# A change to a kernel

A Trainium2 kernel in raw Bass. Each change is traced through the code before it is run; then its result is given, and at the end why.

## The inputs

From the reference program:

~~~python
D_MODEL = 2048
BATCH = 1
SEQ = 512
DEPTH = 1
HEAD_DIM = 128
MOBA_HEADS = 8
MOBA_WIDTH = MOBA_HEADS * HEAD_DIM
MOBA_BLOCK = 256
MOBA_TOPK = 3
MOBA_QROWS = 128
ROPE_THETA = 500000.0
ROPE_DIM = HEAD_DIM // 4
DN_HEADS = 8
DN_KEY_DIM = 128
DN_VAL_DIM = 128
DN_QK_WIDTH = DN_HEADS * DN_KEY_DIM
DN_V_WIDTH = DN_HEADS * DN_VAL_DIM
DN_CONV_WIDTH = 4
DN_CHUNK = 64
MOE_GROUPS = 4
MOE_EXPERTS_PER_GROUP = 8
MOE_EXPERTS = MOE_GROUPS * MOE_EXPERTS_PER_GROUP
MOE_TOPK = 2
MOE_FF = 512
MOE_ROWS = 128
NORM_EPS = 1e-6
N_MOD = 6
IN_SPLITS = (MOBA_WIDTH, MOBA_WIDTH, MOBA_WIDTH, 2 * DN_QK_WIDTH + DN_V_WIDTH, DN_V_WIDTH,
             DN_HEADS, DN_HEADS, D_MODEL, D_MODEL)
IN_WIDTH = 3 * MOBA_WIDTH + 2 * DN_QK_WIDTH + 2 * DN_V_WIDTH + 2 * DN_HEADS + 2 * D_MODEL
kernel_name = "hybrid_moba_gdn_hmoe_block"
~~~

The reference program's inputs, by name, type and shape:

~~~text
x: float32 [1, 512, 2048]
c: float32 [1, 2048]
positions: int32 [1, 512]
w_ada: float32 [1, 2048, 12288]
b_ada: float32 [1, 12288]
norm_mix_pre: float32 [1, 2048]
norm_mix_post: float32 [1, 2048]
norm_ffn_pre: float32 [1, 2048]
norm_ffn_post: float32 [1, 2048]
w_in: float32 [1, 2048, 11280]
conv_w: float32 [1, 4, 3072]
dn_a_log: float32 [1, 8]
dn_dt_bias: float32 [1, 8]
dn_out_norm: float32 [1, 128]
w_branch_moba: float32 [1, 1024, 2048]
w_branch_delta: float32 [1, 1024, 2048]
w_out: float32 [1, 2048, 2048]
router_group_w: float32 [1, 2048, 4]
router_group_b: float32 [1, 4]
router_expert_w: float32 [1, 2048, 32]
router_expert_b: float32 [1, 32]
expert_w_gate: float32 [1, 32, 2048, 512]
expert_w_up: float32 [1, 32, 2048, 512]
expert_w_down: float32 [1, 32, 512, 2048]
~~~

## The kernel

This version passes the check below. Parts that the changes do not touch are left out, as marked.

~~~python
from contextlib import ExitStack, contextmanager
import numpy as np
import concourse.bass as bass
from concourse import mybir
F32 = mybir.dt.float32
F32R = mybir.dt.float32r
I32 = mybir.dt.int32
ALU = mybir.AluOpType
ACT = mybir.ActivationFunctionType
AX = mybir.AxisListType.X
P = 128
SEQ = 512
D = 2048
ND = D // P
NT = SEQ // P
HD = 128
HEADS = 8
WIDTH = HEADS * HD
# ... lines 19 to 21 left out
CHUNK = 64
CONV = 4
GROUPS, PER_GROUP = 4, 8
EXPERTS = GROUPS * PER_GROUP
# ... lines 26 to 29 left out
COLS = 512
# ... lines 31 to 43 left out
(C_ID, C_ONES, C_CUM, C_TAIL, C_DEC, C_CAUSAL, C_RANK, C_ROT, C_LEV) = (0, 1, 2, 3, 4, 5, 6, 7, 8)
N_CONST = C_LEV + len(LEVELS)
def shape_constants():
# ... lines 47 to 61 left out
    planes = np.ascontiguousarray(c.transpose(1, 0, 2))
# ... lines 63 to 68 left out
    return planes, small
class Chain:
    def __init__(self, eng, sem):
        self.eng, self.sem, self.base, self.off = eng, sem, 0, 0
    def do(self, ins):
# ... lines 74 to 81 stand in the diff
    @contextmanager
    def loop(self, n, per):
        base, off = self.base, self.off
        with self.eng.Fori(0, n) as i:
            self.base, self.off = i * per + (base + off), 0
            yield i
            assert self.off == per, f"this loop signals {self.off} times a turn"
        self.base, self.off = base, off + n * per
class Carve:
    def __init__(self, *areas):
        self.areas = [[x, 0] for x in areas]
    def take(self, shape):
        n = int(np.prod(shape[1:]))
        for area in self.areas:
            x, at = area
            if at + n <= x.shape[1]:
                area[1] += n
                part = x[:, at:at + n]
                if len(shape) == 3:
# ... lines 101 to 106 stand in the diff
        starts = {}
        def sb(name, shape, dt=F32):
            starts[name] = -(-nc.sbuf_base // 32) * 32
            return ctx.enter_context(nc.sbuf_tensor(name, shape, dt))
# ... lines 111 to 114 left out
        proj_t = dram("proj_t", [18, NT, P, SEQ])
        proj_n = dram("proj_n", [NT, P, 4 * COLS])
        mod_rows = dram("mod_rows", [16, COLS])
        T_QA, T_KA, T_DN, T_GA, T_GB = 0, 2, 4, 10, 14
        planes = sb("planes", [P, N_CONST, P])
        small = sb("small", [P, 64])
        half_pi = sb("half_pi", [P, 1])
        eps = sb("eps", [P, 1])
# ... lines 123 to 125 left out
        conv_col = sb("conv_col", [P, CONV * 3 * HEADS])
# ... lines 127 to 135 left out
        area = sb("area", [P, 2 * ND, SEQ])
        area_r = rounded("area", [P, 2 * ND, SEQ])
        u_hi, u_lo = area_r[:, 0:ND, :], area_r[:, ND:2 * ND, :]
        area_1, area_2 = area[:, 0:ND, :], area[:, ND:2 * ND, :]
        stage = sb("stage", [P, 4, COLS])
        acc = sb("acc", [P, 2, COLS])
        x_all = sb("x_all", [P, NT, D])
# ... lines 143 to 158 left out
        ps = [ctx.enter_context(nc.psum_tensor(f"ps{i}", [P, 512], F32)) for i in range(8)]
        ident = planes[:, C_ID, :]
        ones = planes[:, C_ONES, :]
# ... lines 162 to 178 left out
        s_ev_a = sem("s_ev_a")
        s_ev_v = sem("s_ev_v")
# ... lines 181 to 187 left out
        s_dve = sem("s_dve")
        s_pool = sem("s_pool")
# ... lines 190 to 193 left out
        yb_t = dram("yb_t", [HEADS, P, SEQ])
        dtb_row = sb("dtb_row", [P, HEADS])
        alog_row = sb("alog_row", [P, HEADS])
        og_row = sb("og_row", [P, HD])
        dec_in = sb("dec_in", [P, 4, NT, HEADS])
        g_nat = sb("g_nat", [P, NT, HEADS])
        beta = sb("beta", [P, NT, HEADS])
        gcum = sb("gcum", [P, NT, HEADS])
# ... lines 202 to 231 stand in the diff
        s_conv = sem("s_conv")
        s_sig = sem("s_sig")
        s_silu = sem("s_silu")
        s_sq = sem("s_sq")
        s_ss = sem("s_ss")
        s_nroot = sem("s_nroot")
        s_unit = sem("s_unit")
        s_gb = sem("s_gb")
        s_gbc = sem("s_gbc")
        s_bbc = sem("s_bbc")
        s_eg = sem("s_eg")
        s_darg = sem("s_darg")
        s_dec = sem("s_dec")
        s_kb = sem("s_kb")
        s_gram = sem("s_gram")
        s_knat = sem("s_knat")
        s_vnat = sem("s_vnat")
        s_nt = sem("s_nt")
        s_qkt = sem("s_qkt")
        s_first = sem("s_first")
        s_kfac = sem("s_kfac")
        s_vb = sem("s_vb")
        s_inv1 = sem("s_inv1")
        s_inv1_out = sem("s_inv1_out")
        s_clev = sem("s_clev")
        s_xm = sem("s_xm")
        s_xc = sem("s_xc")
        s_corr = sem("s_corr")
        s_inv = sem("s_inv")
        s_uw = sem("s_uw")
        s_u = sem("s_u")
        s_w = sem("s_w")
        s_ws = sem("s_ws")
        s_vn = sem("s_vn")
        s_sd = sem("s_sd")
        s_state = sem("s_state")
        s_osq = sem("s_osq")
        s_oms = sem("s_oms")
        s_oroot = sem("s_oroot")
        s_zsig = sem("s_zsig")
        s_on = sem("s_on")
        s_ot = sem("s_ot")
        s_ot_out = sem("s_ot_out")
# ... lines 275 to 281 stand in the diff
            return x[:, :, bass.ds(h, 1)].broadcast_to([P, NT, HD])
        def plane(c):
            return planes[:, c:c + 1, :].broadcast_to([P, NT, P])
        PARTS = [
            (IN_DN, T_DN, 4, False, 12), (IN_DN + 4 * COLS, T_DN + 4, 2, False, None),
# ... lines 287 to 291 left out
        SCALE = HD ** -0.5
        at = Carve(area_1.rearrange("p a b -> p (a b)"), area_2.rearrange("p a b -> p (a b)"))
# ... lines 294 to 315 left out
        N_IN = sum(p[2] for p in PARTS)
# ... lines 317 to 341 left out
        NR = GROUPS + EXPERTS
# ... lines 343 to 444 left out
        def _(sp):
# ... lines 446 to 463 left out
            for col0, row0, n, natural, ada0 in PARTS:
                with sp.Fori(0, n) as c:
# ... lines 466 to 469 left out
                    if ada0 is not None:
                        for s in range(4):
# ... lines 472 to 474 left out
                            sp.dma_start(ada_ring[s].rearrange("p (t n) -> p t n", t=4),
                                         w_ada_v[:, 4 * s:4 * s + 4, bass.ds((c + ada0) * COLS, COLS)]).then_inc(s_ada_slot[s], 16)
# ... lines 477 to 482 left out
            def merge_slot(c, s):
                sp.wait_ge(s_used, (c + N_IN) * 4 + (s + 1))
                sp.dma_start(raw[s][:, :].rearrange("p (t n) -> p t n", t=4),
                             (w_moba, w_delta)[s // 2][:, 4 * (s % 2):4 * (s % 2) + 4, bass.ds(c * COLS, COLS)]).then_inc(s_slot[s], 16)
            for s in range(4):
# ... lines 488 to 493 stand in the diff
            with sp.Fori(0, HEADS // 2) as i:
                for par in range(2):
                    sp.wait_ge(s_av, i * 2 + (par + 1))
                    for dst, first in ((at_q[par], T_QA * 4), (at_k[par], T_KA * 4)):
                        sp.dma_start(dst, tq[bass.ds(i * 2 + (par + first), 1)].rearrange("a p n -> (a p) n")).then_inc(s_at_in[par], 16)
                    sp.dma_start(at_v[par], proj_n[:, :, bass.ds((i * 2 + par) * HD, HD)].rearrange("b p n -> p b n")).then_inc(s_at_in[par], 16)
            sp.wait_ge(s_ya, 16 * HEADS)
            sp.dma_start(area_2[:, 0:HEADS, :], ya_t.rearrange("h p n -> p h n")).then_inc(s_yl, 16)
            sp.dma_start(area_2[:, HEADS:2 * HEADS, :], yb_t.rearrange("h p n -> p h n")).then_inc(s_yl, 16)
            with sp.Fori(1, 4) as c:
# ... lines 504 to 561 left out
        def _(pool):
            done = ada_done = 0
            for col0, row0, n, natural, ada0 in PARTS:
                with pool.Fori(0, n) as c:
                    for b in range(4):
                        pool.wait_ge((s_ev_a, s_ev_v)[b // 2], (c + done) * 2 + (b % 2 + 3))
                        dst = (proj_n[b, :, bass.ds((c + row0) * COLS, COLS)] if natural else
                               proj_t[bass.ds(c + row0, 1), b].rearrange("a p n -> (a p) n"))
                        pool.dma_start(dst,
                                     stage[:, b, :]).then_inc(s_stored[b], 16)
                    if ada0 is not None:
                        pool.wait_ge(s_row, c + (ada_done + 2))
                        pool.dma_start(mod_rows[bass.ds(c + (ada0 - N_ADA1), 1), :], row_out[:, 0, :]).then_inc(s_row_out, 16)
                done += n
                if ada0 is not None:
                    ada_done += n
            for b in range(4):
                pool.wait_ge(s_stored[b], 16 * done)
# ... lines 580 to 603 stand in the diff
                pool.dma_start(ya_t[bass.ds(h, 1)].rearrange("a p n -> (a p) n"), at_o).then_inc(s_ya, 16)
            tg = proj_t.rearrange("c b p n -> (c b) p n")
            with pool.Fori(0, 4) as c:
                for b in range(4):
                    pool.wait_ge(s_merged, c * 4 + (b + 3))
                    for k, first in enumerate((T_GA * 4, T_GB * 4)):
                        pool.dma_start(gate_in[:, (b % 2) * 2 + k, :],
                                       tg[bass.ds(c * 4 + (b + first), 1)].rearrange("a p n -> (a p) n")).then_inc(s_gate[b % 2], 16)
# ... lines 612 to 673 left out
        def _(pe):
# ... lines 675 to 706 left out
            for col0, row0, n, natural, ada0 in PARTS:
                with pe.Fori(0, n) as c:
                    for s in range(4):
                        pe.wait_ge(s_lo, (c + done) * 4 + (s + 1))
                        for b in range(4):
                            if s == 0:
                                pe.wait_ge((s_ev_a, s_ev_v)[b // 2], (c + done) * 2 + (b % 2 + 1))
                            for t in range(4):
# ... lines 715 to 723 left out
                                else:
                                    mm = split3(pe, ps[b][:, :], hi[s % 2][:, part], w_lo[:, part],
# ... lines 726 to 737 left out
            for t in range(NT):
                pe.matmul(ps[5][:, t * HEADS:(t + 1) * HEADS], planes[:, C_CUM, :], g_nat[:, t, :], start=True, stop=True)
                mm = pe.matmul(ps[5][:, (NT + t) * HEADS:(NT + t + 1) * HEADS], planes[:, C_TAIL, :], g_nat[:, t, :], start=True, stop=True)
            mm.then_inc(s_prep_pe, 1)
            def per_tile(bank, lhs, rhs):
                for t in range(NT):
                    c = slice(t * P, (t + 1) * P)
                    mm = pe.matmul(bank[:, c], lhs[:, c], rhs if rhs.shape[1] == P else rhs[:, c], start=True, stop=True)
                return mm
            def per_tile_t(bank, x):
                for t in range(NT):
# ... lines 749 to 839 stand in the diff
                    h = i * 2 + par
                    pe.wait_ge(s_at_in[par], i * 48 + 48)
                    pe.wait_ge(s_pt_out, h * NT)
                    pe.nop(nofuse=True)
                    pe.matmul(ps[4][0:ROPE, :], planes[0:ROPE, C_ROT, 0:ROPE], at_q[par][0:ROPE, :], start=True, stop=True).then_inc(s_rot, 1)
                    pe.matmul(ps[5][0:ROPE, :], planes[0:ROPE, C_ROT, 0:ROPE], at_k[par][0:ROPE, :], start=True, stop=True).then_inc(s_rot, 1)
                    pe.wait_ge(s_roped, h * 2 + 2)
                    pe.wait_ge(s_av_out, h)
                    for m in range(NT):
                        pe.matmul(ps[m][:, 0:(m + 1) * P], at_q[par][:, m * P:(m + 1) * P], at_k[par][:, 0:(m + 1) * P],
# ... lines 850 to 855 left out
                    for k in range(NT):
                        pe.wait_ge(s_pt_out, h * NT + (k + 1))
                        mm = pe.matmul(ps[0][:, k * P:SEQ], at_v[par][:, k, :], prob_t[:, k, k * P:SEQ],
# ... lines 859 to 966 left out
        def _(act):
# ... lines 968 to 1007 left out
            for col0, row0, n, natural, ada0 in PARTS:
                with act.Fori(0, n) as c:
# ... lines 1010 to 1015 left out
                    if ada0 is not None:
                        act.wait_ge(s_mod, c + (N_ADA1 + ada_done + 1))
                        act.wait_ge(s_row_out, (c + ada_done) * 16)
                        act.copy(row_out[:, 0, :], ps[7][0:1, :]).then_inc(s_row, 1)
# ... lines 1020 to 1023 left out
            ch.link(act.activation(dec_in[:, 1, :, :], dec_in[:, 2, :, :], ACT.Exp))
            ch.link(act.activation(alog_row[:, :], alog_row[:, :], ACT.Exp))
            act.activation(dec_in[:, 2, :, :], dec_in[:, 1, :, :], ACT.Ln, bias=planes[:, C_ONES, 0:1]).then_inc(s_prep_a, 1)
            act.activation(beta[:, :, :], ba[:, :, 0:HEADS], ACT.Sigmoid).then_inc(s_prep_a, 1)
            act.wait_ge(s_prep_pe, 3)
            sums = ps[5][:, 0:2 * NT * HEADS].rearrange("p (a t h) -> p a t h", a=2, t=NT)
# ... lines 1030 to 1066 stand in the diff
                    act.wait_ge(s_pt, h)
                    act.activation(prob[:, m, 0:(m + 1) * P], ps[m][:, 0:(m + 1) * P], ACT.Exp, scale=SCALE,
                                   bias=at_max[:, m:m + 1], accum_out=at_sum[:, m:m + 1]).then_inc(s_exp, 1)
                act.wait_ge(s_pt, h + 1)
                for k in range(NT):
                    act.copy(prob_t[:, k, k * P:SEQ], ps[4 + k][:, k * P:SEQ]).then_inc(s_pt_out, 1)
                act.wait_ge(s_av, h + 3)
                act.wait_ge(s_ya, h * 16)
                act.copy(at_o, ps[0][:, :]).then_inc(s_av_out, 1)
# ... lines 1076 to 1154 left out
        def _(dve):
# ... lines 1156 to 1236 left out
            ch.link(dve.tensor_tensor(dec_in[:, 0, :, :], ba[:, :, HEADS:2 * HEADS],
                                      dtb_row[:, :].rearrange("p (a h) -> p a h", a=1).broadcast_to([P, NT, HEADS]), ALU.add))
            ch.link(dve.tensor_scalar(dec_in[:, 1, :, :], dec_in[:, 0, :, :], -1.0, None, ALU.mult))
            dve.tensor_tensor(dec_in[:, 2, :, :], dec_in[:, 0, :, :], dec_in[:, 1, :, :], ALU.min).then_inc(s_prep_v, 1)
            dve.wait_ge(s_prep_a, 8)
            ch.link(dve.scalar_tensor_tensor(dec_in[:, 3, :, :], dec_in[:, 0, :, :], 0.0, dec_in[:, 2, :, :], ALU.max, ALU.add))
            ch.link(dve.tensor_scalar(dec_in[:, 3, :, :], dec_in[:, 3, :, :], -1.0, None, ALU.mult))
            dve.tensor_tensor(g_nat[:, :, :], dec_in[:, 3, :, :],
# ... lines 1245 to 1336 stand in the diff
                    for n, x in enumerate((at_q[par], at_k[par])):
                        dve.wait_ge(s_rot, h * 2 + (n + 1))
                        ch.link(dve.tensor_tensor(rot[0:ROPE, :], ps[4 + n][0:ROPE, :], sin_t[:, :], ALU.mult))
                        if n == 0:
# ... lines 1341 to 1544 left out
    planes, small = shape_constants()
# ... lines 1546 to 1556 left out
~~~

## The check

Each version is built for the chip and then run in the instruction-level simulator with its race detector on. The run must end, and the outputs must be finite and agree with the reference within bounds. A version can fail by a data race, a semaphore race, a deadlock, NaN or inf, wrong values, a read of memory that it has not written, or a refusal by the build. The simulator fills memory that was never written with NaN and refuses most reads of bytes that still belong to an earlier tile.

## Change 1, to the kernel above

~~~diff
--- before.py
+++ after.py
@@ -74,8 +74,8 @@
         ins.then_inc(self.sem, 1)
         self.off += 1
         return ins
-    def sync(self):
-        self.eng.wait_ge(self.sem, self.base + self.off)
+    def sync(self, but=0):
+        self.eng.wait_ge(self.sem, self.base + (self.off - but))
     def link(self, ins):
         self.do(ins)
         self.sync()
@@ -101,6 +101,34 @@
                     part = part.rearrange("p (a b) -> p a b", a=shape[1])
                 return part
         raise ValueError("the areas are full")
+def count(i, k, n, par):
+    return i * (2 * k) + (2 * n + par + 1)
+class DeltaHead:
+    def __init__(self, mem, banks, xin, z_in):
+        self.tb, self.sb, self.xb = banks
+        self.xin = xin
+        self.z_in = z_in
+        self.cv = mem.take([P, 3, SEQ])
+        self.kb = mem.take([P, SEQ])
+        self.e_g = mem.take([P, SEQ])
+        self.q_dec = mem.take([P, SEQ])
+        self.dec = mem.take([P, SEQ])
+        self.n_t = mem.take([P, SEQ])
+        self.qk_t = mem.take([P, SEQ])
+        self.k_bg = mem.take([P, NT, HD])
+        self.k_tail = mem.take([P, NT, HD])
+        self.v_b = mem.take([P, NT, HD])
+        self.inv = mem.take([P, SEQ])
+        self.inv_t = mem.take([P, SEQ])
+        self.state = mem.take([P, HD])
+        self.v_new = mem.take([P, HD])
+        self.g_last = mem.take([P, SEQ // CHUNK])
+        self.o_ms = mem.take([P, NT])
+        self.sq = mem.take([P, 2, SEQ])
+        self.w_t, self.u_sol, self.x_sb = self.e_g, self.kb, self.dec
+        self.z_sig = self.k_bg
+        self.c_lev = [self.cv[:, 1, :], self.cv[:, 2, :]]
+        self.o_out = self.cv[:, 0, :]
 def build(nc, a, out, dram):
     ctx = ExitStack()
     with ctx:
@@ -202,30 +230,12 @@
         tail = sb("tail", [P, NT, HEADS])
         beta_g = sb("beta_g", [P, NT, HEADS])
         PAD = CONV - 1
-        dn = Carve(area_1.rearrange("p a b -> p (a b)"), area_2.rearrange("p a b -> p (a b)"))
-        xin = dn.take([P, 3, PAD + SEQ])
-        cv = dn.take([P, 3, SEQ])
-        kb = dn.take([P, SEQ])
-        e_g = dn.take([P, SEQ])
-        q_dec = dn.take([P, SEQ])
-        dec = dn.take([P, SEQ])
-        n_t = dn.take([P, SEQ])
-        qk_t = dn.take([P, SEQ])
-        k_bg = dn.take([P, NT, HD])
-        k_tail = dn.take([P, NT, HD])
-        v_b = dn.take([P, NT, HD])
-        inv = dn.take([P, SEQ])
-        inv_t = dn.take([P, SEQ])
-        z_in = dn.take([P, NT, HD])
-        state = dn.take([P, HD])
-        v_new = dn.take([P, HD])
-        g_last = dn.take([P, SEQ // CHUNK])
-        o_ms = dn.take([P, NT])
-        w_t, u_sol, x_sb = e_g, kb, dec
-        sq = dn.take([P, 2, SEQ])
-        z_sig = k_bg
-        c_lev = [cv[:, 1, :], cv[:, 2, :]]
-        o_sb = cv[:, 0, :]
+        dn = Carve(area_1.rearrange("p a b -> p (a b)"), area_2.rearrange("p a b -> p (a b)"),
+                   x_all[:, :, :].rearrange("p a b -> p (a b)"))
+        dn_xin = [dn.take([P, 3, PAD + SEQ]) for _ in range(2)]
+        dn_z = [dn.take([P, NT, HD]) for _ in range(2)]
+        dn_heads = [DeltaHead(dn, banks, dn_xin[par], dn_z[par])
+                    for par, banks in enumerate(((ps[4], ps[5], ps[6]), (ps[0], ps[1], ps[7])))]
         s_rows = sem("s_rows")
         s_dn_in = sem("s_dn_in")
         s_dn_z = sem("s_dn_z")
@@ -275,7 +285,6 @@
         s_yb = sem("s_yb")
         NL = len(LEVELS) - 1
         NC = SEQ // CHUNK
-        TB, SB_, XB = ps[4], ps[5], ps[6]
         def tiles(x):
             return x.rearrange("p (t c) -> p t c", t=NT)
         def column(x, h):
@@ -488,6 +497,16 @@
                 merge_slot(0, s)
             for b in range(4):
                 sp.wait_ge(s_stored[b], 16 * N_IN)
+            sp.wait_ge(s_pool, 1)
+            blocks = proj_t.rearrange("c b p n -> (c b) p n")[T_DN * 4:(T_DN + 6) * 4].rearrange("(j h) p n -> h p j n", j=3)
+            with sp.Fori(0, HEADS // 2) as i:
+                sp.wait_ge(s_silu, i * 6)
+                for par in range(2):
+                    sp.dma_start(dn_xin[par][:, :, PAD:PAD + SEQ],
+                                 blocks[bass.ds(i * 2 + par, 1)].rearrange("a p j n -> (a p) j n")).then_inc(s_dn_in, 16)
+                sp.wait_ge(s_on, i * 2)
+                for par in range(2):
+                    sp.dma_start(dn_z[par], proj_n[:, :, bass.ds((i * 2 + par) * HD + WIDTH, HD)].rearrange("b p n -> p b n")).then_inc(s_dn_z, 16)
             sp.wait_ge(s_ot_out, HEADS)
             sp.wait_ge(s_yb, 16 * HEADS)
             tq = proj_t.rearrange("c b p n -> (c b) p n")
@@ -580,24 +599,22 @@
             pool.dma_start(dtb_row[:, :], a["dn_dt_bias"].broadcast_to([P, HEADS])).then_inc(s_rows, 16)
             pool.dma_start(alog_row[:, :], a["dn_a_log"].broadcast_to([P, HEADS])).then_inc(s_rows, 16)
             pool.dma_start(og_row[:, :], a["dn_out_norm"].broadcast_to([P, HD])).then_inc(s_rows, 16)
-            pool.memset(xin[:, :, 0:PAD], 0.0).then_inc(s_pool, 1)
-            pool.wait_ge(s_pool, 1)
-            blocks = proj_t.rearrange("c b p n -> (c b) p n")[T_DN * 4:(T_DN + 6) * 4].rearrange("(j h) p n -> h p j n", j=3)
-            with pool.Fori(0, HEADS) as h:
-                pool.wait_ge(s_unit, h * 2)
-                pool.dma_start(xin[:, :, PAD:PAD + SEQ], blocks[bass.ds(h, 1)].rearrange("a p j n -> (a p) j n")).then_inc(s_dn_in, 16)
-                pool.wait_ge(s_on, h)
-                pool.dma_start(z_in[:, :, :], proj_n[:, :, bass.ds(h * HD + WIDTH, HD)].rearrange("b p n -> p b n")).then_inc(s_dn_z, 16)
+            for par in range(2):
+                ins = pool.memset(dn_xin[par][:, :, 0:PAD], 0.0)
+            ins.then_inc(s_pool, 1)
+            with pool.Fori(0, HEADS // 2) as i:
                 for n in range(NL):
-                    if n == 0:
-                        pool.wait_ge(s_vnat, h + 1)
-                        pool.wait_ge(s_gram, h * 2 + 2)
-                        pool.wait_ge(s_nt, h + 1)
-                    if n >= 2:
-                        pool.wait_ge(s_xm, h * NL + (n - 1))
-                    pool.tensor_tensor(tiles(c_lev[n % 2]), tiles(n_t[:, :]), plane(C_LEV + 1 + n), ALU.mult).then_inc(s_clev, 1)
-                pool.wait_ge(s_ot_out, h + 1)
-                pool.dma_start(yb_t[bass.ds(h, 1)].rearrange("a p n -> (a p) n"), o_sb).then_inc(s_yb, 16)
+                    for par, d in enumerate(dn_heads):
+                        if n == 0:
+                            pool.wait_ge(s_vnat, count(i, 1, 0, par))
+                            pool.wait_ge(s_gram, count(i, 2, 1, par))
+                            pool.wait_ge(s_nt, count(i, 1, 0, par))
+                        if n >= 2:
+                            pool.wait_ge(s_xm, count(i, NL, n - 2, par))
+                        pool.tensor_tensor(tiles(d.c_lev[n % 2]), tiles(d.n_t), plane(C_LEV + 1 + n), ALU.mult).then_inc(s_clev, 1)
+                for par, d in enumerate(dn_heads):
+                    pool.wait_ge(s_ot_out, count(i, 1, 0, par))
+                    pool.dma_start(yb_t[bass.ds(i * 2 + par, 1)].rearrange("a p n -> (a p) n"), d.o_out).then_inc(s_yb, 16)
             pool.wait_ge(s_yb, 16 * HEADS)
             with pool.Fori(0, HEADS) as h:
                 pool.wait_ge(s_av_out, h + 1)
@@ -749,91 +766,105 @@
                     c = slice(t * P, (t + 1) * P)
                     mm = pe.transpose(bank[:, c], x[:, c], ident)
                 return mm
-            def dn_norms(h):
-                for j, bank in ((1, TB), (0, SB_)):
-                    pe.wait_ge(s_sq, h * 2 + (2 - j))
-                    if j == 1:
-                        pe.wait_ge(s_state, h * NC)
-                        pe.wait_ge(s_on, h)
-                        pe.wait_ge(s_ot_out, h)
-                    pe.matmul(bank[:, :], ones, sq[:, j, :], start=True, stop=True).then_inc(s_ss, 1)
-            def dn_decay(h):
-                pe.wait_ge(s_gb, h + 1)
-                per_tile(XB, inv, planes[:, C_CUM, :]).then_inc(s_gbc, 1)
-                pe.wait_ge(s_nroot, h * 2 + 1)
-                per_tile(TB, inv_t, ident).then_inc(s_bbc, 1)
-            def dn_gram(h):
-                pe.wait_ge(s_kb, h + 1)
-                pe.wait_ge(s_nroot, h * 2 + 2)
-                per_tile(SB_, cv[:, 1, :], kb[:, :]).then_inc(s_gram, 1)
-                pe.wait_ge(s_unit, h * 2 + 2)
-                per_tile(TB, cv[:, 1, :], cv[:, 0, :]).then_inc(s_gram, 1)
-            def dn_naturals(h):
-                pe.wait_ge(s_darg, h + 1)
-                per_tile_t(XB, cv[:, 1, :]).then_inc(s_knat, 1)
-                pe.wait_ge(s_silu, h * 3 + 3)
-                pe.wait_ge(s_qkt, h + 1)
-                per_tile_t(TB, cv[:, 2, :]).then_inc(s_vnat, 1)
-                pe.wait_ge(s_first, h + 1)
-                per_tile_t(SB_, inv_t[:, :]).then_inc(s_inv1, 1)
-            def dn_level_x(h, n):
-                if n == 0:
-                    pe.wait_ge(s_inv1_out, h + 1)
-                    pe.wait_ge(s_kfac, h * 2 + 2)
-                else:
-                    pe.wait_ge(s_inv, h * (2 * NL - 1) + 2 * n)
-                pe.wait_ge(s_clev, h * NL + (n + 1))
-                per_tile(XB, c_lev[n % 2], inv[:, :]).then_inc(s_xm, 1)
-            def dn_level_corr(h, n):
-                pe.wait_ge(s_xc, h * NL + (n + 1))
-                if n == 0:
-                    pe.wait_ge(s_vb, h + 1)
-                mm = per_tile(TB, x_sb, inv_t[:, :])
-                if n < NL - 1:
-                    mm = per_tile(SB_, inv_t, x_sb[:, :])
-                mm.then_inc(s_corr, 1)
-            def dn_solve(h):
-                pe.wait_ge(s_inv, (h + 1) * (2 * NL - 1))
-                per_tile(TB, inv_t, v_b[:, :, :].rearrange("p t c -> p (t c)"))
-                per_tile(SB_, k_bg[:, :, :].rearrange("p t c -> p (t c)"), inv_t[:, :]).then_inc(s_uw, 1)
+            def dn_norms(i):
+                for n, j in enumerate((1, 0)):
+                    for par, d in enumerate(dn_heads):
+                        pe.wait_ge(s_sq, count(i, 2, n, par))
+                        if n == 0 and par == 0:
+                            pe.wait_ge(s_state, i * 2 * NC)
+                            pe.wait_ge(s_on, i * 2)
+                            pe.wait_ge(s_ot_out, i * 2)
+                        pe.matmul((d.sb, d.tb)[j][:, :], ones, d.sq[:, j, :], start=True, stop=True).then_inc(s_ss, 1)
+            def dn_decay(i):
+                for par, d in enumerate(dn_heads):
+                    pe.wait_ge(s_gb, count(i, 1, 0, par))
+                    per_tile(d.xb, d.inv, planes[:, C_CUM, :]).then_inc(s_gbc, 1)
+                for par, d in enumerate(dn_heads):
+                    pe.wait_ge(s_nroot, count(i, 2, 0, par))
+                    per_tile(d.tb, d.inv_t, ident).then_inc(s_bbc, 1)
+            def dn_gram(i):
+                for par, d in enumerate(dn_heads):
+                    pe.wait_ge(s_kb, count(i, 1, 0, par))
+                    pe.wait_ge(s_nroot, count(i, 2, 1, par))
+                    per_tile(d.sb, d.cv[:, 1, :], d.kb).then_inc(s_gram, 1)
+                for par, d in enumerate(dn_heads):
+                    pe.wait_ge(s_unit, count(i, 2, 1, par))
+                    per_tile(d.tb, d.cv[:, 1, :], d.cv[:, 0, :]).then_inc(s_gram, 1)
+            def dn_naturals(i):
+                for par, d in enumerate(dn_heads):
+                    pe.wait_ge(s_darg, count(i, 1, 0, par))
+                    per_tile_t(d.xb, d.cv[:, 1, :]).then_inc(s_knat, 1)
+                for par, d in enumerate(dn_heads):
+                    pe.wait_ge(s_silu, count(i, 3, 2, par))
+                    pe.wait_ge(s_qkt, count(i, 1, 0, par))
+                    per_tile_t(d.tb, d.cv[:, 2, :]).then_inc(s_vnat, 1)
+                for par, d in enumerate(dn_heads):
+                    pe.wait_ge(s_first, count(i, 1, 0, par))
+                    per_tile_t(d.sb, d.inv_t).then_inc(s_inv1, 1)
+            def dn_level(i, n):
+                for par, d in enumerate(dn_heads):
+                    if n == 0:
+                        pe.wait_ge(s_inv1_out, count(i, 1, 0, par))
+                        pe.wait_ge(s_kfac, count(i, 1, 0, par))
+                    else:
+                        pe.wait_ge(s_inv, count(i, NL, n - 1, par))
+                    pe.wait_ge(s_clev, count(i, NL, n, par))
+                    per_tile(d.xb, d.c_lev[n % 2], d.inv).then_inc(s_xm, 1)
+                for par, d in enumerate(dn_heads):
+                    pe.wait_ge(s_xc, count(i, NL, n, par))
+                    if n == 0:
+                        pe.wait_ge(s_vb, count(i, 1, 0, par))
+                    mm = per_tile(d.tb, d.x_sb, d.inv_t)
+                    if n < NL - 1:
+                        mm = per_tile(d.sb, d.inv_t, d.x_sb)
+                    mm.then_inc(s_corr, 1)
+            def dn_solve(i):
+                for par, d in enumerate(dn_heads):
+                    pe.wait_ge(s_inv, count(i, NL, NL - 1, par))
+                    per_tile(d.tb, d.inv_t, d.v_b.rearrange("p t c -> p (t c)"))
+                    per_tile(d.sb, d.k_bg.rearrange("p t c -> p (t c)"), d.inv_t).then_inc(s_uw, 1)
             def rows_of(c):
                 return slice((c % 2) * CHUNK, (c % 2 + 1) * CHUNK), c // 2
-            def dn_scan_w(h, c):
+            def dn_scan_w(i, c):
                 r, t = rows_of(c)
-                if c == 1:
-                    pe.wait_ge(s_w, h + 1)
-                pe.wait_ge(s_state, h * NC + c)
-                pe.nop(nofuse=True)
-                pe.matmul(XB[r, 0:HD], w_t[:, c * CHUNK:(c + 1) * CHUNK], state[:, :], start=True, stop=True).then_inc(s_ws, 1)
-            def dn_scan_o(h, c):
+                for par, d in enumerate(dn_heads):
+                    if c == 1:
+                        pe.wait_ge(s_w, count(i, 1, 0, par))
+                    pe.wait_ge(s_state, count(i, NC, c - 1, par))
+                    pe.nop(nofuse=True)
+                    pe.matmul(d.xb[r, 0:HD], d.w_t[:, c * CHUNK:(c + 1) * CHUNK], d.state, start=True, stop=True).then_inc(s_ws, 1)
+            def dn_scan_o(i, c):
                 r, t = rows_of(c)
-                vn = u_sol[r, t * HD:(t + 1) * HD] if c == 0 else v_new[r, :]
-                if c == 0:
-                    pe.wait_ge(s_u, h + 1)
-                    pe.wait_ge(s_w, h + 1)
-                else:
-                    pe.matmul(TB[r, t * HD:(t + 1) * HD], q_dec[:, c * CHUNK:(c + 1) * CHUNK], state[:, :], start=True, stop=False)
-                    pe.wait_ge(s_vn, h * (NC - 1) + c)
-                pe.nop(nofuse=True)
-                pe.matmul(TB[r, t * HD:(t + 1) * HD], qk_t[r, c * CHUNK:(c + 1) * CHUNK], vn, start=c == 0, stop=True)
-                pe.matmul(SB_[:, 0:HD], k_tail[r, t, :], vn, start=True, stop=True).then_inc(s_sd, 1)
-            def dn_out(h):
-                pe.wait_ge(s_on, h + 1)
-                per_tile_t(XB, o_sb).then_inc(s_ot, 1)
-            with pe.Fori(0, HEADS) as h:
-                dn_norms(h)
-                dn_decay(h)
-                dn_gram(h)
-                dn_naturals(h)
+                for par, d in enumerate(dn_heads):
+                    vn = d.u_sol[r, t * HD:(t + 1) * HD] if c == 0 else d.v_new[r, :]
+                    if c == 0:
+                        pe.wait_ge(s_u, count(i, 1, 0, par))
+                        pe.wait_ge(s_w, count(i, 1, 0, par))
+                    else:
+                        pe.matmul(d.tb[r, t * HD:(t + 1) * HD], d.q_dec[:, c * CHUNK:(c + 1) * CHUNK], d.state, start=True, stop=False)
+                        pe.wait_ge(s_vn, count(i, NC - 1, c - 1, par))
+                    pe.nop(nofuse=True)
+                    pe.matmul(d.tb[r, t * HD:(t + 1) * HD], d.qk_t[r, c * CHUNK:(c + 1) * CHUNK], vn, start=c == 0, stop=True)
+                    pe.matmul(d.sb[:, 0:HD], d.k_tail[r, t, :], vn, start=True, stop=True).then_inc(s_sd, 1)
+            def dn_out(i):
+                for par, d in enumerate(dn_heads):
+                    pe.wait_ge(s_on, count(i, 1, 0, par))
+                    per_tile_t(d.xb, d.o_out).then_inc(s_ot, 1)
+            pe.wait_ge(s_ev_a, 2 * N_IN + 2)
+            pe.wait_ge(s_ev_v, 2 * N_IN + 2)
+            with pe.Fori(0, HEADS // 2) as i:
+                dn_norms(i)
+                dn_decay(i)
+                dn_gram(i)
+                dn_naturals(i)
                 for n in range(NL):
-                    dn_level_x(h, n)
-                    dn_level_corr(h, n)
-                dn_solve(h)
+                    dn_level(i, n)
+                dn_solve(i)
                 for c in range(NC):
                     if c:
-                        dn_scan_w(h, c)
-                    dn_scan_o(h, c)
-                dn_out(h)
+                        dn_scan_w(i, c)
+                    dn_scan_o(i, c)
+                dn_out(i)
             pe.sem_inc(s_av, 2)
             with pe.Fori(0, HEADS // 2) as i:
                 for par in range(2):
@@ -1030,37 +1061,49 @@
             ch.do(act.copy(gcum[:, :, :], sums[:, 0]))
             ch.do(act.activation(beta_g[:, :, :], sums[:, 0], ACT.Exp))
             act.activation(tail[:, :, :], sums[:, 1], ACT.Exp).then_inc(s_prep_a, 1)
-            with act.Fori(0, HEADS) as h:
+            with act.Fori(0, HEADS // 2) as i:
                 for n, j in enumerate((1, 0, 2)):
-                    act.wait_ge(s_conv, h * 3 + (n + 1))
-                    act.activation(xin[:, j, PAD:PAD + SEQ], cv[:, j, :], ACT.Sigmoid).then_inc(s_sig, 1)
+                    for par, d in enumerate(dn_heads):
+                        act.wait_ge(s_conv, count(i, 3, n, par))
+                        act.activation(d.xin[:, j, PAD:PAD + SEQ], d.cv[:, j, :], ACT.Sigmoid).then_inc(s_sig, 1)
                 for n, j in enumerate((1, 0)):
-                    act.wait_ge(s_silu, h * 3 + (n + 1))
-                    act.activation(sq[:, j, :], cv[:, j, :], ACT.Square).then_inc(s_sq, 1)
-                for n, (j, bank) in enumerate(((1, TB), (0, SB_))):
-                    act.wait_ge(s_ss, h * 2 + (n + 1))
-                    act.activation(sq[:, j, :], bank[:, :], ACT.Sqrt, bias=eps[:, :]).then_inc(s_nroot, 1)
-                act.wait_ge(s_gbc, h + 1)
-                act.activation(e_g[:, :], XB[:, :], ACT.Exp).then_inc(s_eg, 1)
-                act.wait_ge(s_darg, h + 1)
-                act.activation(dec[:, :], dec[:, :], ACT.Exp).then_inc(s_dec, 1)
-                act.wait_ge(s_inv1, h + 1)
-                act.copy(inv[:, :], SB_[:, :]).then_inc(s_inv1_out, 1)
+                    for par, d in enumerate(dn_heads):
+                        act.wait_ge(s_silu, count(i, 3, n, par))
+                        act.activation(d.sq[:, j, :], d.cv[:, j, :], ACT.Square).then_inc(s_sq, 1)
+                for n, j in enumerate((1, 0)):
+                    for par, d in enumerate(dn_heads):
+                        act.wait_ge(s_ss, count(i, 2, n, par))
+                        act.activation(d.sq[:, j, :], (d.sb, d.tb)[j][:, :], ACT.Sqrt, bias=eps[:, :]).then_inc(s_nroot, 1)
+                for par, d in enumerate(dn_heads):
+                    act.wait_ge(s_gbc, count(i, 1, 0, par))
+                    act.activation(d.e_g, d.xb[:, :], ACT.Exp).then_inc(s_eg, 1)
+                for par, d in enumerate(dn_heads):
+                    act.wait_ge(s_darg, count(i, 1, 0, par))
+                    act.activation(d.dec, d.dec, ACT.Exp).then_inc(s_dec, 1)
+                for par, d in enumerate(dn_heads):
+                    act.wait_ge(s_inv1, count(i, 1, 0, par))
+                    act.copy(d.inv, d.sb[:, :]).then_inc(s_inv1_out, 1)
                 for n in range(NL):
-                    act.wait_ge(s_xm, h * NL + (n + 1))
-                    if n == 0:
-                        act.wait_ge(s_qkt, h + 1)
-                    act.copy(x_sb[:, :], XB[:, :]).then_inc(s_xc, 1)
-                act.wait_ge(s_uw, h + 1)
-                act.copy(u_sol[:, :], TB[:, :]).then_inc(s_u, 1)
-                act.wait_ge(s_dn_z, (h + 1) * 16)
-                act.activation(z_sig[:, :, :], z_in[:, :, :], ACT.Sigmoid).then_inc(s_zsig, 1)
-                act.wait_ge(s_sd, (h + 1) * NC)
-                act.activation(n_t[:, :], TB[:, :], ACT.Square).then_inc(s_osq, 1)
-                act.wait_ge(s_oms, h + 1)
-                act.activation(o_ms[:, :], o_ms[:, :], ACT.Sqrt, scale=1.0 / HD, bias=eps[:, :]).then_inc(s_oroot, 1)
-                act.wait_ge(s_ot, h + 1)
-                act.copy(o_sb, XB[:, :]).then_inc(s_ot_out, 1)
+                    for par, d in enumerate(dn_heads):
+                        act.wait_ge(s_xm, count(i, NL, n, par))
+                        if n == 0:
+                            act.wait_ge(s_qkt, count(i, 1, 0, par))
+                        act.copy(d.x_sb, d.xb[:, :]).then_inc(s_xc, 1)
+                for par, d in enumerate(dn_heads):
+                    act.wait_ge(s_uw, count(i, 1, 0, par))
+                    act.copy(d.u_sol, d.tb[:, :]).then_inc(s_u, 1)
+                act.wait_ge(s_dn_z, i * 32 + 32)
+                for par, d in enumerate(dn_heads):
+                    act.activation(d.z_sig, d.z_in, ACT.Sigmoid).then_inc(s_zsig, 1)
+                for par, d in enumerate(dn_heads):
+                    act.wait_ge(s_sd, count(i, NC, NC - 1, par))
+                    act.activation(d.n_t, d.tb[:, :], ACT.Square).then_inc(s_osq, 1)
+                for par, d in enumerate(dn_heads):
+                    act.wait_ge(s_oms, count(i, 1, 0, par))
+                    act.activation(d.o_ms, d.o_ms, ACT.Sqrt, scale=1.0 / HD, bias=eps[:, :]).then_inc(s_oroot, 1)
+                for par, d in enumerate(dn_heads):
+                    act.wait_ge(s_ot, count(i, 1, 0, par))
+                    act.copy(d.o_out, d.xb[:, :]).then_inc(s_ot_out, 1)
             with act.Fori(0, HEADS) as h:
                 for m in range(NT):
                     act.wait_ge(s_nmax, h * NT + (m + 1))
@@ -1245,92 +1288,122 @@
                               alog_row[:, :].rearrange("p (a h) -> p a h", a=1).broadcast_to([P, NT, HEADS]), ALU.mult).then_inc(s_prep_v, 1)
             dve.wait_ge(s_prep_a, 9)
             ch.link(dve.tensor_tensor(beta_g[:, :, :], beta_g[:, :, :], beta[:, :, :], ALU.mult))
-            with ch.loop(HEADS, 22) as h:
-                dve.wait_ge(s_dn_in, (h + 1) * 16)
+            with ch.loop(HEADS // 2, 54) as i:
+                dve.wait_ge(s_dn_in, i * 32 + 32)
                 for j in (1, 0, 2):
                     for k in range(CONV):
-                        w = conv_col[:, bass.ds(h + (k * 3 * HEADS + j * HEADS), 1)]
-                        src = xin[:, j, k:k + SEQ]
-                        if k == 0:
-                            ch.link(dve.tensor_scalar(cv[:, j, :], src, w, None, ALU.mult))
-                        else:
-                            ins = dve.scalar_tensor_tensor(cv[:, j, :], src, w, cv[:, j, :], ALU.mult, ALU.add)
-                            if k < CONV - 1:
-                                ch.link(ins)
+                        for par, d in enumerate(dn_heads):
+                            w = conv_col[:, bass.ds(i * 2 + (k * 3 * HEADS + j * HEADS + par), 1)]
+                            src = d.xin[:, j, k:k + SEQ]
+                            if k == 0:
+                                ch.do(dve.tensor_scalar(d.cv[:, j, :], src, w, None, ALU.mult))
                             else:
-                                ins.then_inc(s_conv, 1)
+                                ch.sync(but=0 if par and k == CONV - 1 else 1)
+                                ins = dve.scalar_tensor_tensor(d.cv[:, j, :], src, w, d.cv[:, j, :], ALU.mult, ALU.add)
+                                if k < CONV - 1:
+                                    ch.do(ins)
+                                else:
+                                    ins.then_inc(s_conv, 1)
                 for n, j in enumerate((1, 0, 2)):
-                    dve.wait_ge(s_sig, h * 3 + (n + 1))
-                    dve.tensor_tensor(cv[:, j, :], cv[:, j, :], xin[:, j, PAD:PAD + SEQ], ALU.mult).then_inc(s_silu, 1)
-                ch.do(dve.tensor_copy(tiles(inv[:, :]), column(g_nat, h)))
-                dve.tensor_copy(tiles(inv_t[:, :]), column(beta, h)).then_inc(s_gb, 1)
+                    for par, d in enumerate(dn_heads):
+                        dve.wait_ge(s_sig, count(i, 3, n, par))
+                        dve.tensor_tensor(d.cv[:, j, :], d.cv[:, j, :], d.xin[:, j, PAD:PAD + SEQ], ALU.mult).then_inc(s_silu, 1)
+                for par, d in enumerate(dn_heads):
+                    ch.do(dve.tensor_copy(tiles(d.inv), column(g_nat, i * 2 + par)))
+                    dve.tensor_copy(tiles(d.inv_t), column(beta, i * 2 + par)).then_inc(s_gb, 1)
                 for n, j in enumerate((1, 0)):
-                    dve.wait_ge(s_nroot, h * 2 + (n + 1))
-                    ch.link(dve.reciprocal(sq[:, j, :], sq[:, j, :]))
-                    dve.scalar_tensor_tensor(cv[:, j, :], cv[:, j, :], 1.0 if j else HD ** -0.5, sq[:, j, :],
-                                             ALU.mult, ALU.mult).then_inc(s_unit, 1)
-                dve.wait_ge(s_bbc, h + 1)
-                dve.wait_ge(s_unit, h * 2 + 1)
-                dve.tensor_tensor(kb[:, :], cv[:, 1, :], TB[:, :], ALU.mult).then_inc(s_kb, 1)
-                dve.wait_ge(s_eg, h + 1)
-                for t in range(NT):
-                    c = slice(t * P, (t + 1) * P)
-                    ins = dve.scalar_tensor_tensor(dec[:, c], XB[:, c], gcum[:, t, bass.ds(h, 1)], planes[:, C_DEC, :],
-                                                   ALU.subtract, ALU.add)
-                    ins.then_inc(s_darg, 1) if t == NT - 1 else ch.do(ins)
-                dve.wait_ge(s_unit, h * 2 + 2)
-                ch.do(dve.tensor_tensor(q_dec[:, :], cv[:, 0, :], e_g[:, :], ALU.mult))
-                ch.do(dve.tensor_copy(g_last[:, :], e_g[:, CHUNK - 1::CHUNK]))
-                dve.wait_ge(s_dec, h + 1)
-                dve.wait_ge(s_gram, h * 2 + 1)
-                dve.tensor_tensor(n_t[:, :], SB_[:, :], dec[:, :], ALU.mult).then_inc(s_nt, 1)
-                dve.wait_ge(s_gram, h * 2 + 2)
-                dve.tensor_tensor(qk_t[:, :], TB[:, :], dec[:, :], ALU.mult).then_inc(s_qkt, 1)
-                dve.wait_ge(s_nt, h + 1)
-                dve.wait_ge(s_gbc, h + 1)
-                dve.wait_ge(s_bbc, h + 1)
-                ch.link(dve.tensor_tensor(tiles(inv_t[:, :]), tiles(n_t[:, :]), plane(C_LEV), ALU.mult))
-                dve.tensor_tensor(tiles(inv_t[:, :]), plane(C_ID), tiles(inv_t[:, :]), ALU.subtract).then_inc(s_first, 1)
-                dve.wait_ge(s_knat, h + 1)
-                dve.tensor_tensor(k_bg[:, :, :], tiles(XB[:, :]), column(beta_g, h), ALU.mult).then_inc(s_kfac, 1)
-                dve.tensor_tensor(k_tail[:, :, :], tiles(XB[:, :]), column(tail, h), ALU.mult).then_inc(s_kfac, 1)
-                dve.wait_ge(s_vnat, h + 1)
-                dve.tensor_tensor(v_b[:, :, :], tiles(TB[:, :]), column(beta, h), ALU.mult).then_inc(s_vb, 1)
+                    for par, d in enumerate(dn_heads):
+                        dve.wait_ge(s_nroot, count(i, 2, n, par))
+                        ch.do(dve.reciprocal(d.sq[:, j, :], d.sq[:, j, :]))
+                    for par, d in enumerate(dn_heads):
+                        ch.sync(but=1 - par)
+                        dve.scalar_tensor_tensor(d.cv[:, j, :], d.cv[:, j, :], 1.0 if j else HD ** -0.5, d.sq[:, j, :],
+                                                 ALU.mult, ALU.mult).then_inc(s_unit, 1)
+                for par, d in enumerate(dn_heads):
+                    dve.wait_ge(s_bbc, count(i, 1, 0, par))
+                    dve.wait_ge(s_unit, count(i, 2, 0, par))
+                    dve.tensor_tensor(d.kb, d.cv[:, 1, :], d.tb[:, :], ALU.mult).then_inc(s_kb, 1)
+                for par, d in enumerate(dn_heads):
+                    dve.wait_ge(s_eg, count(i, 1, 0, par))
+                    for t in range(NT):
+                        c = slice(t * P, (t + 1) * P)
+                        ins = dve.scalar_tensor_tensor(d.dec[:, c], d.xb[:, c], gcum[:, t, bass.ds(i * 2 + par, 1)], planes[:, C_DEC, :],
+                                                       ALU.subtract, ALU.add)
+                        ins.then_inc(s_darg, 1) if t == NT - 1 else ch.do(ins)
+                for par, d in enumerate(dn_heads):
+                    dve.wait_ge(s_unit, count(i, 2, 1, par))
+                    ch.do(dve.tensor_tensor(d.q_dec, d.cv[:, 0, :], d.e_g, ALU.mult))
+                    ch.do(dve.tensor_copy(d.g_last, d.e_g[:, CHUNK - 1::CHUNK]))
+                for par, d in enumerate(dn_heads):
+                    dve.wait_ge(s_dec, count(i, 1, 0, par))
+                    dve.wait_ge(s_gram, count(i, 2, 0, par))
+                    dve.tensor_tensor(d.n_t, d.sb[:, :], d.dec, ALU.mult).then_inc(s_nt, 1)
+                for par, d in enumerate(dn_heads):
+                    dve.wait_ge(s_gram, count(i, 2, 1, par))
+                    dve.tensor_tensor(d.qk_t, d.tb[:, :], d.dec, ALU.mult).then_inc(s_qkt, 1)
+                for par, d in enumerate(dn_heads):
+                    dve.wait_ge(s_nt, count(i, 1, 0, par))
+                    dve.wait_ge(s_gbc, count(i, 1, 0, par))
+                    dve.wait_ge(s_bbc, count(i, 1, 0, par))
+                    ch.do(dve.tensor_tensor(tiles(d.inv_t), tiles(d.n_t), plane(C_LEV), ALU.mult))
+                for par, d in enumerate(dn_heads):
+                    ch.sync(but=1 - par)
+                    dve.tensor_tensor(tiles(d.inv_t), plane(C_ID), tiles(d.inv_t), ALU.subtract).then_inc(s_first, 1)
+                for par, d in enumerate(dn_heads):
+                    dve.wait_ge(s_knat, count(i, 1, 0, par))
+                    ch.do(dve.tensor_tensor(d.k_bg, tiles(d.xb[:, :]), column(beta_g, i * 2 + par), ALU.mult))
+                    dve.tensor_tensor(d.k_tail, tiles(d.xb[:, :]), column(tail, i * 2 + par), ALU.mult).then_inc(s_kfac, 1)
+                for par, d in enumerate(dn_heads):
+                    dve.wait_ge(s_vnat, count(i, 1, 0, par))
+                    dve.tensor_tensor(d.v_b, tiles(d.tb[:, :]), column(beta, i * 2 + par), ALU.mult).then_inc(s_vb, 1)
                 for n in range(NL):
-                    dve.wait_ge(s_corr, h * NL + (n + 1))
-                    if n < NL - 1:
-                        dve.tensor_tensor(inv_t[:, :], inv_t[:, :], TB[:, :], ALU.subtract).then_inc(s_inv, 1)
-                        dve.tensor_tensor(inv[:, :], inv[:, :], SB_[:, :], ALU.subtract).then_inc(s_inv, 1)
-                        dve.wait_ge(s_inv, h * (2 * NL - 1) + (2 * n + 2))
-                    else:
-                        dve.tensor_tensor(inv_t[:, :], inv_t[:, :], TB[:, :], ALU.subtract).then_inc(s_inv, 1)
-                dve.wait_ge(s_uw, h + 1)
-                dve.tensor_copy(w_t[:, :], SB_[:, :]).then_inc(s_w, 1)
+                    for par, d in enumerate(dn_heads):
+                        dve.wait_ge(s_corr, count(i, NL, n, par))
+                        dve.wait_ge(s_inv if n else s_first, count(i, NL if n else 1, n - 1 if n else 0, par))
+                        ins = dve.tensor_tensor(d.inv_t, d.inv_t, d.tb[:, :], ALU.subtract)
+                        if n < NL - 1:
+                            ch.do(ins)
+                            ins = dve.tensor_tensor(d.inv, d.inv, d.sb[:, :], ALU.subtract)
+                        ins.then_inc(s_inv, 1)
+                for par, d in enumerate(dn_heads):
+                    dve.wait_ge(s_uw, count(i, 1, 0, par))
+                    dve.tensor_copy(d.w_t, d.sb[:, :]).then_inc(s_w, 1)
                 for c in range(NC):
                     r, t = slice((c % 2) * CHUNK, (c % 2 + 1) * CHUNK), c // 2
                     if c:
-                        dve.wait_ge(s_ws, h * (NC - 1) + c)
-                        if c == 1:
-                            dve.wait_ge(s_u, h + 1)
-                        dve.tensor_tensor(v_new[r, :], u_sol[r, t * HD:(t + 1) * HD], XB[r, 0:HD], ALU.subtract).then_inc(s_vn, 1)
-                    dve.wait_ge(s_sd, h * NC + (c + 1))
-                    if c == 0:
-                        dve.tensor_copy(state[:, :], SB_[:, 0:HD]).then_inc(s_state, 1)
-                    else:
-                        dve.wait_ge(s_state, h * NC + c)
-                        dve.scalar_tensor_tensor(state[:, :], state[:, :], g_last[:, c:c + 1], SB_[:, 0:HD],
-                                                 ALU.mult, ALU.add).then_inc(s_state, 1)
-                dve.wait_ge(s_osq, h + 1)
-                dve.tensor_reduce(o_ms[:, :], tiles(n_t[:, :]), AX, ALU.add).then_inc(s_oms, 1)
-                dve.wait_ge(s_zsig, h + 1)
-                ch.link(dve.tensor_tensor(z_sig[:, :, :], z_sig[:, :, :], z_in[:, :, :], ALU.mult))
-                ch.link(dve.tensor_tensor(z_sig[:, :, :], z_sig[:, :, :],
-                                          og_row[:, :].rearrange("p (a c) -> p a c", a=1).broadcast_to([P, NT, HD]), ALU.mult))
-                dve.wait_ge(s_oroot, h + 1)
-                ch.link(dve.reciprocal(o_ms[:, :], o_ms[:, :]))
-                dve.wait_ge(s_yb, h * 16)
-                ch.link(dve.tensor_tensor(tiles(o_sb), tiles(TB[:, :]), o_ms[:, :].rearrange("p (t a) -> p t a", a=1).broadcast_to([P, NT, HD]), ALU.mult))
-                dve.tensor_tensor(tiles(o_sb), tiles(o_sb), z_sig[:, :, :], ALU.mult).then_inc(s_on, 1)
+                        for par, d in enumerate(dn_heads):
+                            dve.wait_ge(s_ws, count(i, NC - 1, c - 1, par))
+                            if c == 1:
+                                dve.wait_ge(s_u, count(i, 1, 0, par))
+                            dve.tensor_tensor(d.v_new[r, :], d.u_sol[r, t * HD:(t + 1) * HD], d.xb[r, 0:HD], ALU.subtract).then_inc(s_vn, 1)
+                    for par, d in enumerate(dn_heads):
+                        dve.wait_ge(s_sd, count(i, NC, c, par))
+                        if c == 0:
+                            dve.tensor_copy(d.state, d.sb[:, 0:HD]).then_inc(s_state, 1)
+                        else:
+                            dve.wait_ge(s_state, count(i, NC, c - 1, par))
+                            dve.scalar_tensor_tensor(d.state, d.state, d.g_last[:, c:c + 1], d.sb[:, 0:HD],
+                                                     ALU.mult, ALU.add).then_inc(s_state, 1)
+                for par, d in enumerate(dn_heads):
+                    dve.wait_ge(s_zsig, count(i, 1, 0, par))
+                    ch.do(dve.tensor_tensor(d.z_sig, d.z_sig, d.z_in, ALU.mult))
+                for par, d in enumerate(dn_heads):
+                    ch.sync(but=1)
+                    ch.do(dve.tensor_tensor(d.z_sig, d.z_sig,
+                                            og_row[:, :].rearrange("p (a c) -> p a c", a=1).broadcast_to([P, NT, HD]), ALU.mult))
+                for par, d in enumerate(dn_heads):
+                    dve.wait_ge(s_osq, count(i, 1, 0, par))
+                    dve.tensor_reduce(d.o_ms, tiles(d.n_t), AX, ALU.add).then_inc(s_oms, 1)
+                for par, d in enumerate(dn_heads):
+                    dve.wait_ge(s_oroot, count(i, 1, 0, par))
+                    ch.do(dve.reciprocal(d.o_ms, d.o_ms))
+                dve.wait_ge(s_yb, i * 32)
+                for par, d in enumerate(dn_heads):
+                    ch.sync(but=1)
+                    ch.do(dve.tensor_tensor(tiles(d.o_out), tiles(d.tb[:, :]), d.o_ms.rearrange("p (t a) -> p t a", a=1).broadcast_to([P, NT, HD]), ALU.mult))
+                for par, d in enumerate(dn_heads):
+                    ch.sync(but=1 - par)
+                    dve.tensor_tensor(tiles(d.o_out), tiles(d.o_out), d.z_sig, ALU.mult).then_inc(s_on, 1)
             with ch.loop(HEADS // 2, 2 * 16) as i:
                 for par in range(2):
                     h = i * 2 + par
~~~

### Trace

1. Hunks in order.
 - `Chain.sync(but=0)` waits on `base + (off - but)`.
 - `count` and `DeltaHead` are added: one full buffer set and three PSUM banks per head, with `o_out = self.cv[:, 0, :]`, `c_lev` on `cv[:, 1]` and `cv[:, 2]`, and `z_sig = k_bg`.
 - `dn` now carves `area_1`, `area_2` and `x_all`; there are two `dn_xin`, two `dn_z`, and banks (4,5,6) and (0,1,7).
 - SP takes over the `s_dn_in` and `s_dn_z` loads. Pool keeps the pad memsets, `s_clev` and the `yb_t` stores.
 - PE, ACT and DVE run HEADS // 2 = 4 trips over two heads, with renumbered waits; the DVE chain signals 54 per trip.

2. Does 54 match the chain signals? Convolution: 3 j × 3 k × 2 = 18. `inv` copies 2 (20), reciprocals 4 (24), `dec` 3 × 2 = 6 (30), `q_dec` and `g_last` 4 (34), `inv_t` 2 (36), `k_bg` 2 (38). Levels add 2(NL-1). The tail adds 4 + 2 + 2 = 8. So 46 + 2(NL-1) = 54 gives NL = 5, which suits chunk 64 with six levels. The count fits.

3. Does `sync(but=...)` name the right producer? At k=1, par 0, `off` is 2 and the wait is for 1, the own k=0 result; then `off` is 3 and par 1 waits for 2. At k=3, `off` is 6: par 0 waits for 5 and par 1 for 6. The `o_ms` and `o_out` tail follows the same pattern. Each wait covers its own head.

4. Do the `count` values match production order? `count(0,2,1,1)` is 4, the fourth `s_sq`, produced j-outer and par-inner. `s_gram` has two par loops, so n=1 gives 3 and 4. `s_sd` at c=7, i=0 gives 15 and 16. `s_state` totals 16 per trip, matching `i * 2 * NC` with NC = 8. `s_inv` has five signals per head, and PE waits for `count(i, NL, n - 1, par)`. `s_kfac` drops to one per head, attached to `k_tail` behind `k_bg` on the same FIFO engine. These agree.

5. Does the carve fit? `area_1`: xin 3090, z 1024 (4114), head 0 `cv` to 5650, four 512 pieces to 7698; `n_t` would reach 8210 > 8192 and goes to `area_2`. Head 0 fills `area_2` to 4608; head 1 `cv` reaches 6144 and its next four pieces end at exactly 8192. The rest uses `x_all` up to 4736 of 8192 columns. It fits. Whether `x_all` is needed later or reloaded is decided in omitted lines, so nothing is concluded.

6. Are banks 0, 1 and 7 free at the first trip? PE waits for `s_ev_a` and `s_ev_v` at `2 * N_IN + 2`, the highest value that Pool also waits for. Bank 7's copy `act.copy(row_out[:, 0, :], ps[7][0:1, :])` precedes the delta activations on in-order ACT, and PE waits for `s_sq` before any use. At the exit, PE's `s_on` wait in `dn_out` covers the last readers of banks 0 and 1. Bank 7's final reader is the ACT `o_out` copy, ahead of the attention activations. No conflict is found.

7. Are the pads set before use? Pool's memsets are followed by `ins.then_inc(s_pool, 1)`. SP waits for `s_pool` 1, loads, and DVE waits for `s_dn_in` 32. Each Q7 core takes its own FIFO in order, so the second memset's completion covers the first. Closed.

8. Can the SP loads cycle or overwrite? At i=1, SP waits for `s_silu` 6; both heads' six products have then read `xin`. The z load waits for `s_on` 2, after the last `z_in` reads. DVE needs no later SP action to reach those values. No cycle is seen.

9. Which waits left with Pool's old load? Formerly one Pool loop issued the head h `yb_t` store after `pool.wait_ge(s_ot_out, h + 1)`, and only then looped round to issue the next `xin` load. DVE's wait for `s_dn_in` therefore implied that PE's transpose and ACT's `o_sb` copy were over, with the store ahead of the load on Pool's queue. The SP load waits for `s_silu, i * 6` alone. Does anything else keep the next convolution off `cv[:, 0, :]`?

10. Run trip 0 to trip 1. DVE ends trip 0 with `dve.tensor_tensor(tiles(d.o_out), ..., d.z_sig, ...).then_inc(s_on, 1)`. Then three engines use the same bytes:
 - PE waits for `s_on` and runs `per_tile_t(d.xb, d.o_out)`, reading them;
 - ACT waits for `s_ot` and runs `act.copy(d.o_out, d.xb[:, :])`, writing them;
 - Pool waits for `s_ot_out` and stores `d.o_out` to `yb_t`, reading them.

 Meanwhile SP passed `s_silu` 6 early in trip 0, so `s_dn_in` may already be 64. DVE's first trip 1 wait, `i * 32 + 32` = 64, passes at once. It runs j=1 into `cv[:, 1]` (eight instructions), then j=0, k=0: `dve.tensor_scalar(d.cv[:, j, :], src, w, None, ALU.mult)`, writing `cv[:, 0]`, which is `o_out`.

11. Could another wait order this? DVE's `dve.wait_ge(s_yb, i * 32)` sits at the trip's end, long after the convolution. PE's `pe.wait_ge(s_ot_out, i * 2)` in `dn_norms` holds PE, not DVE's convolution. ACT reaches the trip 1 sigmoid after its copy, but the j=0 convolution is issued without waiting for `s_sig`. The chain waits concern only `s_dve`. SP's trip 1 load precedes its `s_on` wait. Nothing connects `s_ot`, `s_ot_out` or `s_yb` to the overwrite. The Trainium skill's overview states that engines are independent and unsynchronised access to the same memory is a real hazard.

12. The other aliases differ. `cv[:, 1]` and `cv[:, 2]` as `c_lev` are last read by PE's level matmuls, ahead of `s_corr` and `s_on`. `k_bg` as `z_sig` is written after PE's solve: ACT waits for `s_uw` of both heads first. Those close.

13. Weighing: a missing order on `cv[:, 0]` from the second trip, against ACT's write, PE's read and Pool's store, exists on every schedule. Wrong `yb_t` values could follow, but the race detector should meet the unordered accesses first. The unseen use of `x_all` could matter only later. The forecast is a data race.

Verdict before the run: it fails with a data race (chance of passing: 5 in 100).

### Result

The version failed with a data race.

~~~text
RaceCondition: Single-core race (core 0)
WRITE(area) without proper synchronization with prior op READ(area) that updates s_yb to 16, but this WRITE only waited on s_yb >= 0. The prior op is SDMA packets on SWDGE queue 0 (qPoolDynamic) engines 0,1,2,3,4,5,6,7,8,9,10,11,12,13,14,15 (#107 on engine 0).
Prior Instruction I-1391 :  PL DMACopy out=[dt.float32@yb_t_dram_set:R[Pool_tmp_1389][[512, 128], [1, 512]], R64[Pool_bcreg1_lo:Pool_bcreg1_hi]] in=[dt.float32@area_set+4114:[[16384, 128], [1, 512]], R64[Pool_bcreg1_lo:Pool_bcreg1_hi]] queue=qPoolDynamic mode=Copy oob_is_err=True cce_op=AluOpType.bypass single_packet=False ant_dge_precooked=False  update:S[s_yb]+=16
Current Instruction I-7143 : DVE TensorScalarPtr out=[dt.float32@area_set+4114:[[16384, 128], [1, 512]]] in=[dt.float32@area_set:[[16384, 128], [1, 512]], dt.float32@conv_col_set:R[DVE_tmp_7146][[96, 128], [1, 1]]] op0=AluOpType.mult reverse0=False op1=AluOpType.bypass reverse1=False apply_transpose=False is_tensor_scalar_addr=False is_scalar_tensor_tensor=False is_tensor_tensor_scan=False negate_second_output=False  update:S[s_dve]++1
~~~

## Trying a fix

Steps 9 to 11 found this fault. The message's `area` write at column 4114 is head 0's `cv[:, 0, :]`, unordered after Pool's `yb_t` store, having waited only for `s_yb` 0. The trip's `s_yb` wait must precede the j=0 convolution; both heads share it.

~~~diff
--- before.py
+++ after.py
@@ -1292,4 +1292,6 @@
                 dve.wait_ge(s_dn_in, i * 32 + 32)
                 for j in (1, 0, 2):
+                    if j == 0:
+                        dve.wait_ge(s_yb, i * 32)
                     for k in range(CONV):
                         for par, d in enumerate(dn_heads):
@@ -1398,5 +1400,4 @@
                     dve.wait_ge(s_oroot, count(i, 1, 0, par))
                     ch.do(dve.reciprocal(d.o_ms, d.o_ms))
-                dve.wait_ge(s_yb, i * 32)
                 for par, d in enumerate(dn_heads):
                     ch.sync(but=1)
~~~

At trip i, `s_yb` at `i * 32` means that both stores of every earlier trip have landed. Each store follows `s_ot_out`, hence ACT's copy and PE's transpose, so all three accesses close. Those stores need nothing from the new trip, so no cycle arises, and the chain count stays 54. The remaining risk is a second fault hidden behind the first, above all a left-out later use of `x_all`; a pass is likely. Chance of passing: 84 in 100.

The patched version passed the check.

The run confirms that waiting for `s_yb` before the j=0 convolution cures the race in the simulator; the patched version was not run on a chip. The later use of `x_all`, feared in the forecast, did no harm. The patch gives up overlap of a trip's j=0 and j=2 convolutions with the last stores, and head 0 waits for head 1's store too. An SP wait for `s_yb` before the `dn_xin` load would also serve, but holds back the load.

## Why change 1 failed

The rule that decides it: a write must be ordered after an earlier read of the same bytes, and a completion count orders it only if it covers that read.

The passing kernel queued store, then load, on Pool's one queue. Within one queue of one DMA engine, a later packet's write comes after an earlier packet's read. Both transfers span 128 partitions and so all 16 engines, so the full `s_dn_in` count covered the store's reads of `o_sb`.

A chip (not run) could store convolution data in `yb_t`: the Trainium skill's overview calls unsynchronised access a real hazard.

The trace in hindsight. The forecast was right, by the real cause. Step 9 decided it, with the order lost with Pool's load; steps 10 and 11 hold too, and found the tail's `s_yb` wait too late.

Step 5's "The rest uses `x_all`" is inexact: head 1's `state`, `g_last` and `o_ms` still fit at the end of `area_1` (7966 to 8106), and only so does `x_all` end at 4736. Recounted: 46 + 2(NL-1) = 54, `cv` at 4114, 64 on `s_dn_in`, eight j=1 instructions.

Step 2 took NL = 5 by fitting an unprinted `LEVELS`, and step 5 left the later use of `x_all` open. The patched version keeps both the 54 and the carve, and passes, which settles them for the simulator. Of the three accesses in step 13, the message names only the store.

To carry over. When a load moves to another engine's queue, list what its completion semaphore also proved about earlier work on the old queue, and check each aliased buffer's first write of the next trip against that list.
